# A change to a kernel

A Trainium2 kernel in raw Bass. Each change is traced through the code before it is run; then its result is given, and at the end why.

## The inputs

From the reference program:

~~~python
D_MODEL = 1024
BATCH = 1
SEQ = 256
DEPTH = 1
D_MIX = D_MODEL
D_MLSTM = D_MIX // 2
D_DIFF = D_MIX - D_MLSTM
ML_HEADS = 4
ML_HD = D_MLSTM // ML_HEADS
CONV_W = 4
CHUNK = 128
DA_HEADS = 4
DA_VD = D_DIFF // DA_HEADS
DA_QD = DA_VD // 2
Q_BLOCK = 128
REL_BUCKETS = 32
REL_MAX_DIST = 128
N_GROUPS = 4
EXP_PER_GROUP = 8
N_EXPERTS = N_GROUPS * EXP_PER_GROUP
TOP_K_FINE = 2
D_FF_EXP = 512
EPS = 1e-6
SUBLN_EPS = 1e-5
IN_COLS = 3 * D_MLSTM + 3 * D_DIFF
DEPTH_2 = 2
PLE_DIM = 256
D_FF = 2816
ROPE_THETA = 10000.0
RET_THETA = 10000.0
N_NORMS = 7
A_HEADS = 4
A_DK = 128
A_DV = 128
A_CHUNK = 64
B_Q_HEADS = 8
B_KV_HEADS = 2
B_HEAD_DIM = 64
B_WINDOW = 128
B_BLOCK = 128
C_HEADS = 4
C_DK = 256
C_DV = 512
C_CHUNK = 128
N_EVEN = (DEPTH_2 + 1) // 2
N_ODD = DEPTH_2 // 2
A_KW = A_HEADS * A_DK
A_VW = A_HEADS * A_DV
B_QW = B_Q_HEADS * B_HEAD_DIM
B_KW = B_KV_HEADS * B_HEAD_DIM
EVEN_IN = 2 * A_KW + 2 * A_VW + B_QW + 2 * B_KW
EVEN_OUT = A_VW + B_QW
C_KW = C_HEADS * C_DK
def setup_inputs(seed=0):
    out = dict(first_inputs(seed))
    for name, value in second_inputs(seed + 1).items():
        if name != "x":
            out[name + "_2"] = value
    return out
def setup_inputs(seed=0):
    import zlib
    import numpy as np
    out = dict(_drawn_inputs(seed))
    spreads = {}
    factors = {'b_rg': 3.401,
     'b_re': 3.521,
     'hgrn_lb_2': 6.872,
     'conv_b': 5.058,
     'm_norm_g': 3.312,
     'm_skip': 12.664,
     'da_norm_g': 2.976,
     'norm2_g': 2.815}
    for name, (base, spread) in spreads.items():
        noise = np.random.default_rng([zlib.crc32(name.encode()), seed]).standard_normal(out[name].shape)
        drawn = base * np.exp(spread * noise) if base else spread * noise
        out[name] = __import__('jax').numpy.asarray(drawn.astype(out[name].dtype))
    for name, factor in factors.items():
        out[name] = (out[name] * factor).astype(out[name].dtype)
    return out
~~~

## The kernel

This version passes the check below. Parts that the changes do not touch are left out, as marked.

~~~python
from contextlib import ExitStack
import numpy as np
import concourse.bass as bass
from concourse import mybir
ALU = mybir.AluOpType
ACT = mybir.ActivationFunctionType
F32 = mybir.dt.float32
F32R = mybir.dt.float32r
I32 = mybir.dt.int32
AX = mybir.AxisListType.X
P = 128
T = 256
NT = T // P
D = 1024
KC = D // P
UNIT = 2048
RING = 6
# ... lines 18 to 81 left out
def two_block_kernel(nc, a, out):
# ... lines 83 to 86 left out
    with ctx:
# ... lines 88 to 90 left out
        def sig(name):
            if name not in signals:
                signals[name] = ctx.enter_context(nc.semaphore(name))
            return signals[name]
        ring_at = (nc.sbuf_base + 31) // 32 * 32
        raw = sb("raw", [P, RING, UNIT])
        wl = nc.alloc_sbuf_tensor_at("wl", [P, RING, UNIT], F32R, offset=ring_at)
        wh = sb("wh", [P, RING, UNIT], F32R)
# ... lines 99 to 104 left out
        scr = sb("scr", [P, 2048])
        cA = sb("cA", [P, ALWAYS.shape[1]])
        cB = sb("cB", [P, SECOND.shape[1]])
        gb = sb("gb", [P, D])
        vrow = gb[:, 0:256]
        vcol = sb("vcol", [P, 256])
        sm = sb("sm", [P, 176])
        nrounds_i = sb("nrounds_i", [1, 8], I32)
        acc = ctx.enter_context(nc.psum_tensor("acc", [P, 4, 512], F32))
        pw = ctx.enter_context(nc.psum_tensor("pw", [P, 4, 512], F32))
        def two(ap):
            return ap.rearrange("p (c t) -> p c t", c=2)
# ... lines 117 to 121 left out
        ident = cst("ident")
# ... lines 123 to 183 left out
        junk = arena[:, 4096:6144].rearrange("p (t d) -> p t d", t=NT)
        diag = arena[:, 6144:6400].rearrange("p (t n) -> p t n", t=NT)
# ... lines 186 to 217 left out
            def more(self, name, n=1):
                self.seen[name] = self.seen.get(name, 0) + n
                self.eng.wait_ge(sig(name), self.seen[name])
# ... lines 221 to 236 left out
        def _(sp):
# ... lines 238 to 325 left out
            for u in range(2):
                sp.wait_ge(sig("m_used"), nr * (PAIRS * PU) + ((PAIRS - 1) * PU + M_SLOT.index(u) + 1))
                sp.wait_ge(sig("x_loaded"), 16)
                sp.dma_start(raw[:, u, :].rearrange("p (k n) -> p k n", k=KC), cols_unit(w1, u * FF)).then_inc(sig(f"b_landed{u}"), 16)
# ... lines 330 to 357 left out
            for t in range(NT):
                for half in range(2):
                    sp.wait_ge(sig("out_ready"), 2 * t + half + 1)
                    part = slice(half * 512, (half + 1) * 512)
                    sp.dma_start(out_v[:, t, part], x[:, t, part]).then_inc(sig("out_stored"), 16)
            sp.wait_ge(sig("out_stored"), 64)
        @block.gpsimd
        def _(pool):
# ... lines 366 to 405 left out
            for l in range(2):
# ... lines 407 to 420 left out
                if l == 1:
                    for b in range(8):
                        w.more("out_high")
                        c = (2 * b + 8) % 16
                        pool.tensor_tensor(al[:, c:c + 2, :], two(go[:, b * 512:(b + 1) * 512]),
                                           rd[:, c:c + 2, :], ALU.subtract).then_inc(sig("act_ready"), 1)
# ... lines 427 to 433 left out
        def _(pe):
# ... lines 435 to 530 left out
            for t in range(NT):
                w.more("xn_ready")
                for c in range(KC):
                    last = pe.transpose(turned_at(c, t * P, (t + 1) * P), xn[:, t, c * P:(c + 1) * P], ident)
                    if t == 0 and c == KC - 1:
                        w.more("gain_rows", 32)
                        pe.transpose(acc[:, 2, 0:P], vrow[:, 0:P], ident).then_inc(sig("gains_turned"), 1)
# ... lines 538 to 609 left out
            pe.transpose(acc[:, 0, 0:P], vrow[:, P:2 * P], ident).then_inc(sig("rows_turned"), 1)
# ... lines 611 to 640 left out
            mm(acc[0:NH, 0, T:2 * T], ident[0:2 * NH, NH:2 * NH], both_gates).then_inc(sig("psum_for_dve"), 1)
# ... lines 642 to 825 left out
            pe.sem_inc(sig("b_used"), RING)
# ... lines 827 to 864 left out
            def ffn(l, n, idx):
                u0 = UB[(l, f"ffn{n}")]
                if idx == 0:
                    turn_normed((29, 0))
                    pairs_of("b", u0, 0, arriving=True).then_inc(sig("b_used"), 1)
                    pairs_of("b", u0 + 1, 2).then_inc(sig("b_used"), 1)
                else:
# ... lines 872 to 875 left out
                    pair_tile("b", u0, 1, 2, slots).then_inc(sig("b_used"), 2)
                def step(it, b, last=False):
                    u, n = u0 + 2 + 3 * b, activations(idx, b)
                    by_tile = idx > 0 and b == 0
                    if not by_tile:
                        pe.wait_ge(sig("ff_gate"), it * 2 + n)
                    pairs_of("b", u, 0, it=it, per=6).then_inc(sig("b_used"), 1)
# ... lines 883 to 890 left out
                    pairs_of("b", u + 1, 2, it=it, per=6).then_inc(sig("b_used"), 1)
# ... lines 892 to 904 left out
                if n == 2:
                    w.more("p_loaded", 16)
                    pe.wait_ge(sig("ff_gate"), activations(idx, FB - 1))
# ... lines 908 to 911 left out
                last_rows("b", ((u0 + 31, 10), (u0 + 32, 8)), lambda i: pe.wait_ge(sig("ff_ready"), activations(idx, FB - 2 + i)))
            def ple(l):
                v0 = UB[(l, "ple_proj")]
                def weighted(u, chunk, t, dst, start, stop, halves=(0, 1)):
                    unit_ready("b", u)
                    s = u % RING
                    for kk in range(2):
                        for half in halves:
                            c = kk * D + half * 512
                            last = mm3(dst[:, half, :], ah[:, chunk + kk, tok(t)], al[:, chunk + kk, tok(t)], wh[:, s, c:c + 512],
                                       wl[:, s, c:c + 512], start and kk == 0, stop and kk == 1)
                    return last
                def turn_plain(t):
                    for c in range(KC):
                        last = pe.transpose(plain_turned(t, c), x[:, t, c * P:(c + 1) * P], ident)
# ... lines 927 to 932 left out
                weighted(v0, 12, 1, pw[:, 2:4, :], True, True).then_inc(sig("b_used"), 1)
# ... lines 934 to 948 left out
                last.then_inc(sig("b_used"), 4)
            def even():
# ... lines 951 to 953 left out
                tile_features(u0, 1).then_inc(sig("b_used"), 1)
# ... lines 955 to 967 left out
                def logits(s):
# ... lines 969 to 972 left out
                    for h in (2 * s, 2 * s + 1):
                        rows_ = slice(64 * (h % 2), 64 * (h % 2) + 64)
# ... lines 975 to 978 left out
                def values(s):
                    for h in (2 * s, 2 * s + 1):
                        w.more("weights_ready")
                        for j in range(3):
                            last = pe.transpose(acc[:, h % 2, j * P:(j + 1) * P], swl[h % 2][:, j * P:(j + 1) * P], ident)
# ... lines 984 to 993 left out
                for p in range(1, 11):
# ... lines 995 to 1004 left out
                    last.then_inc(sig("b_used"), 1)
# ... lines 1006 to 1053 left out
            def odd():
                u0 = UB[(1, "mix_in")]
                slots = slice(0, RING, RING - 1)
                turn_tile(0, 2)
                pair_tile("b", u0, 0, 0, slots)
                pair_tile("b", u0, 1, 0, slots).then_inc(sig("b_used"), 2)
                def pairs(h):
# ... lines 1061 to 1064 left out
                    for part, (s0, c0, n) in enumerate(((0, 0, T), (P, T, P))):
# ... lines 1066 to 1080 left out
                def turn_head(h):
# ... lines 1082 to 1084 left out
                    for cc in range(4):
                        for t in range(NT):
                            last = pe.transpose(pw[:, 2 + cc // 2, (cc % 2) * T + t * P:(cc % 2) * T + (t + 1) * P],
                                                oo[:, t * 4 + h, cc * P:(cc + 1) * P], ident)
                        if cc % 2:
                            last.then_inc(sig("ro_turned"), 1)
                def go_unit(p, bank):
                    features("b", u0 + p, bank).then_inc(sig("b_used"), 1)
                for p in range(2, 10):
# ... lines 1094 to 1097 left out
                    pairs_of("b", u0 + p, 2 - 2 * (p % 2)).then_inc(sig("b_used"), 1)
# ... lines 1099 to 1101 left out
                for v in range(1, 4):
                    if v >= 2:
                        w.more("proj_evac")
                    token_pair("b", u0 + 9 + 2 * v, 2 - 2 * (v % 2)).then_inc(sig("b_used"), 2)
# ... lines 1106 to 1148 left out
        def _(act):
            w = Waits(act)
            def split(ep, u, it=0, per=0):
                act.wait_ge(sig(f"{ep}_landed{u % RING}"), 16 * ((per // RING) * it + (u // RING + 1)))
                act.activation(wh[:, u % RING, :], raw[:, u % RING, :], ACT.Copy).then_inc(sig(f"{ep}_hi"), 1)
# ... lines 1154 to 1167 left out
            act.activation(junk1[:, 1, :], x[:, 1, :], ACT.Square, accum_out=sm[:, 11:12]).then_inc(sig("act_step"), 1)
# ... lines 1169 to 1175 left out
            act.activation(wh[:, 0, 0:1024], raw[:, 0, 0:1024], ACT.Copy).then_inc(sig("act_for_dve"), 1)
            act.activation(wh[:, 0, 1024:2048], raw[:, 0, 1024:2048], ACT.Copy).then_inc(sig("a_hi"), 1)
# ... lines 1178 to 1197 left out
            def diff_exps(h):
                w.more("exponents_ready", 2)
                lo = dlog[h % 2]
                for c in range(2):
                    k = 96 + 4 * (h % 2) + c
                    act.activation(lo[:, c, 0:P], lo[:, c, 0:P], ACT.Exp, bias=sm[:, k:k + 1],
                                   accum_out=sm[:, k + 8:k + 9]).then_inc(sig("exponentials"), 1)
                    act.activation(lo[:, c, P:P + T], lo[:, c, P:P + T], ACT.Exp, bias=sm[:, k + 2:k + 3],
                                   accum_out=sm[:, k + 10:k + 11]).then_inc(sig("exponentials"), 1)
# ... lines 1207 to 1239 left out
            act.activation(scr[0:NH, 1024:1280], scr[0:NH, 1280:1536], ACT.Exp, scale=-1.0).then_inc(sig("gate_exp"), 1)
            w.more("gate_exp")
            act.activation(scr[0:NH, 1280:1536], scr[0:NH, 1024:1280], ACT.Ln, bias=1.0).then_inc(sig("act_result"), 1)
            evac_in(5)
            w.more("psum_for_act")
            act.activation(gb[:, :].rearrange("p (b n) -> p b n", b=2), pw[:, 2:4, :], ACT.Copy).then_inc(sig("bias_ready"), 1)
# ... lines 1246 to 1261 left out
            for g in range(2 * NH):
                act.activation(square_out[:, g, :], ob[:, g // NH, g % NH, :], ACT.Square, bias=sm[:, 40 + g:41 + g],
                               accum_out=sm[:, 64 + g:65 + g]).then_inc(sig("squares"), 1)
# ... lines 1265 to 1291 left out
            def sum_root(t, factor=1.0):
                w.more("sum_ready")
                act.activation(sm[:, 12 + t:13 + t], sm[:, 10 + t:11 + t], ACT.Sqrt, scale=factor / D,
                               bias=eps_col(factor)).then_inc(sig("rms_ready"), 1)
            def square_x(t, to=junk):
                for half in range(2):
                    w.more("x_new")
                    part = slice(half * 512, (half + 1) * 512)
                    act.activation(to[:, t, part], x[:, t, part], ACT.Square,
                                   accum_out=sm[:, 152 + 2 * t + half:153 + 2 * t + half]).then_inc(sig("squares"), 1)
                sum_root(t)
            sqrt_table()
            for t in range(NT):
                square_x(t, junk1)
# ... lines 1306 to 1327 left out
                        act.activation(xg_low, pw[:, 2, :], ACT.Copy).then_inc(sig("xg_low"), 1)
                    act.wait_ge(sig("gu_turned"), i * 2 + (e + 1))
                    act.activation(silu_s, gate_T[e], ACT.Silu).then_inc(sig("silu"), 1)
                act.wait_ge(sig("selT_ready"), i + 1)
                act.wait_ge(sig("m_used"), i * PU + PU)
                for half in range(2):
                    act.activation(y_hi[:, half * 512:(half + 1) * 512], pw[:, 1 - half, :], ACT.Copy, scale=slot_gate).then_inc(sig("y_high"), 1)
            pair(0)
# ... lines 1336 to 1348 stand in the diff
            def high_tile(t, chunks, col, spare):
                for c in chunks:
                    if c in (0, 1, 2, 5):
                        w.more("turned")
                    act.activation(ah[:, c, tok(t)], tile_turned(t, c, spare), ACT.Copy, scale=col(c)).then_inc(sig("high"), 1)
            def plain_high_tile(t):
                for c in range(KC):
                    if c % 4 == 0:
                        w.more("turned")
                    act.activation(ah[:, c, tok(t)], plain_turned(t, c), ACT.Copy).then_inc(sig("high"), 1)
            def ffn(l, n, idx):
# ... lines 1360 to 1365 stand in the diff
                    act.activation(g, g, ACT.Silu).then_inc(sig("ff_silu"), 1)
                    act.wait_ge(sig("ff_hid"), it * 2 + activations(idx, b))
                    act.activation(ah[:, 8 + 2 * par:10 + 2 * par, :],
                                   two(scr[:, 1024 + par * 512:1536 + par * 512]), ACT.Copy).then_inc(sig("ff_high"), 1)
                if idx == 0:
                    silu_table()
                def step(it, b):
                    u = u0 + 2 + 3 * b
# ... lines 1374 to 1377 left out
                if idx == 0:
                    step(0, 0)
                else:
                    if idx == 2:
# ... lines 1382 to 1384 left out
                    for t in range(NT):
# ... lines 1386 to 1389 left out
                        act.activation(gate_tok[:, t, :], pw[:, 2 + t, 0:256], ACT.Silu).then_inc(sig("act_for_dve"), 1)
                    split("b", u0 + 4)
                    w.more("psum_for_act")
                    act.activation(ah[:, 8:10, :], two(acc[:, 0, :]), ACT.Copy).then_inc(sig("act_for_dve"), 1)
                step(0, 1)
                with act.Fori(0, 3) as it:
                    for par in range(2):
                        step(it, 2 + par)
# ... lines 1398 to 1402 left out
                if n == 2:
                    w.more("psum_for_act")
                    act.activation(ah[:, 12:14, :], two(pw[:, 0, :]), ACT.Copy).then_inc(sig("high"), 1)
                ahead(u0 + 35, 1)
                residual_rms(u0 + 32, 4.0, n == 1, (lambda c: norm_col(l, 2, c)) if n == 1 else None, 2)
            def residual_rms(u, factor, normed=True, col=None, spare=0):
                sqrt_table()
                for t in range(NT):
                    between = col is not None and t == 1
# ... lines 1412 to 1415 left out
                    for half in range(2):
                        if half == 1:
                            w.more("gained")
                        act.activation(junk[:, t, half * 512:(half + 1) * 512], acc[:, 2 * t + half, :], ACT.Square,
                                       accum_out=sm[:, 152 + 2 * t + half:153 + 2 * t + half]).then_inc(sig("squares"), 1)
                        if between:
                            high_tile(0, (half,), col, spare)
                    sum_root(t, factor)
                    if between:
                        high_tile(0, (2, 3, 4), col, spare)
                    if normed:
                        for half in range(2):
                            square_of_x(t, half)
                            if between and half == 0:
                                high_tile(0, (5, 6, 7), col, spare)
                        sum_root(t)
                if col is not None:
# ... lines 1433 to 1435 left out
            def square_of_x(t, half):
                w.more("x_new")
                part = slice(half * 512, (half + 1) * 512)
                act.activation(junk[:, t, part], x[:, t, part], ACT.Square,
                               accum_out=sm[:, 152 + 2 * t + half:153 + 2 * t + half]).then_inc(sig("squares"), 1)
            def gated_rms(u, col=None):
                for t in range(NT):
# ... lines 1443 to 1445 left out
                    for half in range(2):
                        if t == 1 and half == 0:
                            w.more("psum_for_act")
                        if t == 1 and half == 1:
                            if col is not None:
                                high_tile(0, range(KC), col, 0)
                            used("b", u)
                        act.activation(sg[:, t, half * 512:(half + 1) * 512], acc[:, 2 * t + half, :], ACT.Sigmoid).then_inc(sig("act_for_dve"), 1)
# ... lines 1454 to 1459 left out
                    sum_root(t)
                    if col is not None:
                        for half in range(2):
                            square_of_x(t, half)
                        sum_root(t)
                if col is not None:
                    high_tile(1, range(KC), col, 0)
            def square_of_y(t, half):
                w.more("ple_y")
                act.activation(junk[:, t, half * 512:(half + 1) * 512], sg[:, t, half * 512:(half + 1) * 512], ACT.Square,
                               accum_out=sm[:, 152 + 2 * t + half:153 + 2 * t + half]).then_inc(sig("squares"), 1)
# ... lines 1471 to 1475 left out
            def ple(l):
                w.passed("x_new", 4)
# ... lines 1478 to 1489 left out
            def even():
# ... lines 1491 to 1514 left out
                def exponentials(s):
                    for h in (2 * s, 2 * s + 1):
                        k = 96 + 8 * (h % 2)
                        w.more("exponents_ready")
                        for t, (c0, n) in enumerate(((0, P), (P, T))):
                            e = swl[h % 2][:, c0:c0 + n]
                            act.activation(e, e, ACT.Exp, bias=sm[:, k + t:k + t + 1], accum_out=sm[:, k + 2 + t:k + 3 + t]).then_inc(sig("exponentials"), 1)
# ... lines 1522 to 1556 left out
                for b in range(2):
                    act.activation(ah[:, 8 + 2 * b:10 + 2 * b, :], two(acc[:, 2 + b, :]), ACT.Copy).then_inc(sig("high"), 1)
# ... lines 1559 to 1572 left out
            def odd():
# ... lines 1574 to 1584 left out
                def head_copies(h):
                    w.more("heads_ready")
                    for t in range(NT):
# ... lines 1588 to 1590 left out
                        act.activation(acc[:, 2 + t, :], acc[:, 2 + t, :], ACT.Square, accum_out=sm[:, 136 + g:137 + g]).then_inc(sig("ro_copied"), 1)
                    w.more("ro_copied", 2)
                def out_high(h):
                    for b in (2 * h, 2 * h + 1):
                        w.more("ry", 2)
                        c = (2 * b + 8) % 16
                        act.activation(ah[:, c:c + 2, :], two(go[:, b * 512:(b + 1) * 512]), ACT.Copy).then_inc(sig("out_high"), 1)
# ... lines 1598 to 1638 left out
        def _(dve):
# ... lines 1640 to 1643 left out
            def split(ep, u, it=0, per=0):
                dve.wait_ge(sig(f"{ep}_hi"), per * it + (u + 1))
                dve.tensor_tensor(wl[:, u % RING, :], raw[:, u % RING, :], wh[:, u % RING, :].bitcast(F32),
                                  ALU.subtract).then_inc(sig(f"{ep}_lo"), 1)
            def lows(col, chunks=range(KC)):
                for c in chunks:
# ... lines 1650 to 1653 left out
                    dve.scalar_tensor_tensor(al[:, c, :], turned_at(c), col(c), rd[:, c, :], ALU.mult,
                                             ALU.subtract).then_inc(sig("act_ready"), 1)
            def low_tile(t, chunks, col, spare):
                for c in chunks:
                    if c in (0, 1, 2, 5):
                        w.more("high", 1 if c < 2 else 3)
                    dve.scalar_tensor_tensor(al[:, c, tok(t)], tile_turned(t, c, spare), col(c), rd[:, c, tok(t)], ALU.mult,
                                             ALU.subtract).then_inc(sig("act_ready"), 1)
            def plain_low_tile(t):
                for c in range(KC):
                    if c % 4 == 0:
                        w.more("high", 4)
                    dve.tensor_tensor(al[:, c, tok(t)], plain_turned(t, c), rd[:, c, tok(t)],
                                      ALU.subtract).then_inc(sig("act_ready"), 1)
# ... lines 1668 to 1672 left out
            dve.tensor_tensor_reduce(scr[:, D:2 * D], x[:, 0, :], x[:, 0, :], 1.0 / D, EPS,
                                     ALU.mult, ALU.add, sm[:, 10:11]).then_inc(sig("meansq_ready"), 1)
            dve.wait_ge(sig("meansq_ready"), 1)
            for t in range(NT):
                w.more("rms_ready")
                then(dve.reciprocal(sm[:, 14 + t:15 + t], sm[:, 12 + t:13 + t]))
                dve.tensor_scalar(scr[:, t * D:(t + 1) * D], x[:, t, :], sm[:, 14 + t:15 + t], None, ALU.mult).then_inc(sig("xn_ready"), 1)
# ... lines 1680 to 1682 left out
            w.more("act_for_dve")
            dve.tensor_tensor(wl[:, 0, 0:1024], raw[:, 0, 0:1024], wh[:, 0, 0:1024].bitcast(F32), ALU.subtract).then_inc(sig("dve_for_pe"), 1)
            dve.wait_ge(sig("a_hi"), 1)
            dve.tensor_tensor(wl[:, 0, 1024:2048], raw[:, 0, 1024:2048], wh[:, 0, 1024:2048].bitcast(F32), ALU.subtract).then_inc(sig("a_lo"), 1)
# ... lines 1687 to 1704 left out
            def lam():
                then(dve.tensor_tensor(sm[:, 92:93], sm[:, 90:91], sm[:, 91:92], ALU.subtract))
# ... lines 1707 to 1709 left out
            def gate_rows():
                w.more("psum_for_dve")
                f, g_abs, g_ln, g_i = (scr[0:NH, k:k + T] for k in (768, 1280, 1280, 1536))
                ones_row = scr[0:NH, 1792:2048]
# ... lines 1714 to 1717 left out
                dve.tensor_scalar(g_i, acc[0:NH, 0, 0:T], gbias[0:NH, 0:1], None, ALU.add).then_inc(sig("dve_step"), 1)
                then(dve.tensor_scalar(f, f, 0.0, None, ALU.min), n=2)
                w.more("act_result", 2)
                then(dve.tensor_tensor(f, f, g_ln, ALU.subtract))
                fsum = scr[0:NH, 1024:1280]
                then(dve.tensor_tensor_scan(fsum, ones_row, f, 0.0, ALU.mult, ALU.add))
                then(dve.tensor_tensor(a_row, g_i, fsum, ALU.subtract))
# ... lines 1725 to 1747 left out
            for h in range(NH):
                e = mw[h]
                mrow = acc[:, 2 + h // 2, (h % 2) * T:(h % 2 + 1) * T]
                dve.tensor_scalar(e[:, 0:T], mrow, sm[:, 16 + h:17 + h], 0.0, ALU.subtract, ALU.max).then_inc(sig("dve_step"), 1)
                then(dve.tensor_scalar(e[:, T:T + P], mrow[:, P:T], sm[:, 20 + h:21 + h], 0.0, ALU.subtract, ALU.max), n=2)
                dve.sem_inc(sig("exponents_ready"), 1)
            def diff_max(h):
# ... lines 1755 to 1760 left out
                    dve.scalar_tensor_tensor(lo[:, :, c0:c0 + n], b[:, :, c0:c0 + n], 64 ** -0.5, bias, ALU.mult, ALU.add).then_inc(sig("dve_step"), 1)
                w.more("dve_step", 2)
                dve.sem_inc(sig("pairs_used"), 1)
                for t, (c0, n) in enumerate(((0, P), (P, T))):
                    dve.tensor_reduce(sm[:, k + 2 * t:k + 2 * t + 2], lo[:, :, c0:c0 + n], AX, ALU.max, negate=True).then_inc(sig("exponents_ready"), 1)
            def diff_weights(h):
# ... lines 1767 to 1772 left out
                    dve.tensor_scalar(lo[:, 1, c0:c0 + n], lo[:, 1, c0:c0 + n], sm[:, 113 + 2 * t:114 + 2 * t], None, ALU.mult).then_inc(sig("dve_step"), 1)
# ... lines 1774 to 1776 left out
                for t, (c0, n) in enumerate(((0, P), (P, T))):
                    dve.scalar_tensor_tensor(dmix[:, c0:c0 + n], lo[:, 0, c0:c0 + n], sm[:, 112 + 2 * t:113 + 2 * t],
                                             lo[:, 1, c0:c0 + n], ALU.mult, ALU.subtract).then_inc(sig("dve_step"), 1)
# ... lines 1780 to 1804 left out
            then(dve.reduce_sum(means, obf, AX))
# ... lines 1806 to 1812 left out
            w.more("squares", 8)
# ... lines 1814 to 1826 left out
            def head_rstd(src, eps):
                sq = scr[:, 0:1024].rearrange("p (g d) -> p g d", g=8)
                then(dve.tensor_tensor(sq, src, src, ALU.mult))
                then(dve.reduce_sum(sm[:, 64:72], sq, AX))
# ... lines 1831 to 1840 left out
            def gated_lows(heads):
                for h in heads:
                    w.more("high")
                    dve.scalar_tensor_tensor(al[:, 8 + h, :], y_of(h), 0.5, rd[:, 8 + h, :], ALU.mult,
                                             ALU.subtract).then_inc(sig("act_ready"), 1)
# ... lines 1846 to 1848 left out
                dve.scalar_tensor_tensor(y_of(h), src, small_col(V_MG + h), y_of(h), ALU.mult, ALU.add).then_inc(sig("dve_step"), 1)
# ... lines 1850 to 1867 left out
            for h in range(NH):
                if h % 2 == 0:
                    w.more("high", 2)
                dve.scalar_tensor_tensor(al[:, 12 + h, :], pw[:, h // 2, (h % 2) * T:(h % 2 + 1) * T], sm[:, 93:94],
                                         rd[:, 12 + h, :], ALU.mult, ALU.subtract).then_inc(sig("act_ready"), 1)
# ... lines 1873 to 1876 left out
            def halves(t):
                return [(h, x[:, t, h * 512:(h + 1) * 512]) for h in range(2)]
            def sum_halves(t):
                w.more("squares", 2)
                dve.tensor_tensor(sm[:, 10 + t:11 + t], sm[:, 152 + 2 * t:153 + 2 * t], sm[:, 153 + 2 * t:154 + 2 * t],
                                  ALU.add).then_inc(sig("sum_ready"), 1)
            def rstd(t):
                w.more("rms_ready")
                then(dve.reciprocal(sm[:, 14 + t:15 + t], sm[:, 12 + t:13 + t]))
            w.more("gain_loaded", 16)
            for t in range(NT):
# ... lines 1888 to 1891 left out
                for h, xh in halves(t):
                    dve.tensor_tensor(xh, xh, acc[:, 2 * t + h, :], ALU.add).then_inc(sig("x_new"), 1)
                w.more("x_new", 2)
                sum_halves(t)
                rstd(t)
                for half in range(2):
                    ks_ = slice(4 * half, 4 * half + 4)
                    dve.scalar_tensor_tensor(h2[:, t, ks_, :].rearrange("p k f -> p f k"), x[:, t, :].rearrange("p (f k) -> p f k", k=KC)[:, :, ks_],
                                             sm[:, 14 + t:15 + t], gb[:, :].rearrange("p (f k) -> p f k", k=KC)[:, :, ks_],
# ... lines 1901 to 1907 left out
                dve.tensor_tensor(lr[:, t, :], acc[:, 0, t * 36:(t + 1) * 36], br, ALU.add).then_inc(sig("dve_step"), 1)
# ... lines 1909 to 1913 left out
            def first_max(src, n, top, hot, tie):
                then(dve.tensor_reduce(top, src, AX, ALU.max))
                then(dve.tensor_tensor(hot, src, wide(top, n), ALU.is_equal))
                then(dve.tensor_tensor(hot, hot, tie.unsqueeze(1).broadcast_to([P, NT, n]), ALU.mult))
                then(dve.tensor_reduce(rt[:, 84:86], hot, AX, ALU.max))
# ... lines 1919 to 1923 left out
            then(dve.tensor_tensor(r3(72, 4), lg, wide(gtop, 4), ALU.subtract))
# ... lines 1925 to 1931 left out
            then(dve.reduce_sum(sel8, prod.rearrange("p (t g j) -> p t j g", t=NT, g=4), AX))
# ... lines 1933 to 1937 left out
            then(dve.tensor_tensor(rt[:, 82:84], top2, top1, ALU.subtract))
# ... lines 1939 to 1950 left out
            then(dve.reduce_sum(rt[:, 228:230], r3(72, 4), AX))
# ... lines 1952 to 1958 left out
                dve.scalar_tensor_tensor(pos_all[:, t, 0:32], masks[:, t, :], -BIG, acc[:, 1, t * 32:(t + 1) * 32], ALU.mult, ALU.add).then_inc(sig("dve_step"), 1)
            then(dve.tensor_reduce(rt[:, 256:257], acc[:, 1, 64:96], AX, ALU.max), n=3)
# ... lines 1961 to 1971 left out
                dve.tensor_scalar(pos_all[:, :, r * 32:(r + 1) * 32], pos_all[:, :, 0:32], -float(r * CAP), None, ALU.add).then_inc(sig("dve_step"), 1)
                dve.tensor_copy(gate_all[:, :, r * 32:(r + 1) * 32], gate_all[:, :, 0:32]).then_inc(sig("dve_step"), 1)
                dve.tensor_scalar(rt[:, 256 + r:257 + r], rt[:, 256:257], r * CAP + 0.5, None, ALU.is_gt).then_inc(sig("dve_step"), 1)
            w.more("dve_step", 3 * (ROUNDS - 1))
            then(dve.reduce_sum(rt[:, 260:261], rt[:, 257:256 + ROUNDS], AX))
# ... lines 1977 to 1983 left out
            def pair(i):
# ... lines 1985 to 1993 left out
                dve.wait_ge(sig("silu"), i * 2 + 2)
                dve.tensor_tensor(hid[:, 1, :, :], silu_s, up_T[1], ALU.mult).then_inc(sig("hid_ready"), 1)
                dve.wait_ge(sig("gathered"), i + 2)
                dve.tensor_copy(xg_high, pw[:, 3, :]).then_inc(sig("xg_ready"), 1)
                for half in range(2):
                    dve.wait_ge(sig("y_high"), i * 2 + (half + 1))
                    dve.scalar_tensor_tensor(y_lo[:, half * 512:(half + 1) * 512], pw[:, 1 - half, :], slot_gate,
                                             y_hi[:, half * 512:(half + 1) * 512].bitcast(F32), ALU.mult, ALU.subtract).then_inc(sig("y_ready"), 1)
# ... lines 2002 to 2027 stand in the diff
                    split("b", u + j)
            def normed_half(t, h):
                dve.scalar_tensor_tensor(x[:, t, h * 512:(h + 1) * 512], scr[:, t * D + h * 512:t * D + (h + 1) * 512],
                                         sm[:, 14 + t:15 + t], x[:, t, h * 512:(h + 1) * 512],
                                         ALU.mult, ALU.add).then_inc(sig("x_new"), 1)
            def add_normed(u, normed=True, col=None, spare=0):
                w.more("gain_loaded", 16)
                for t in range(NT):
                    between = col is not None and t == 1
                    if t == 0:
                        w.more("first_tile")
                    else:
                        dve.wait_ge(sig("b_used"), u + 1 + RING)
                    dve.tensor_tensor(scr[:, t * D + 512:(t + 1) * D], acc[:, 2 * t + 1, :], gb[:, 512:D], ALU.mult).then_inc(sig("gained"), 1)
                    w.more("squares")
                    dve.tensor_tensor(scr[:, t * D:t * D + 512], acc[:, 2 * t, :], gb[:, 0:512], ALU.mult).then_inc(sig("dve_step"), 1)
                    if between:
                        low_tile(0, (0,), col, spare)
# ... lines 2046 to 2049 left out
                    w.more("squares")
                    dve.tensor_tensor(sm[:, 10 + t:11 + t], sm[:, 152 + 2 * t:153 + 2 * t], sm[:, 153 + 2 * t:154 + 2 * t],
                                      ALU.add).then_inc(sig("sum_ready"), 1)
                    if between:
                        low_tile(0, (1,), col, spare)
                    rstd(t)
                    normed_half(t, 0)
                    if between:
                        low_tile(0, (2, 3, 4), col, spare)
                    normed_half(t, 1)
                    if between:
                        low_tile(0, (5, 6, 7), col, spare)
                    w.more("x_new", 2)
                    if col is not None and spare == 2 and t == 0:
                        dve.sem_inc(sig("pos_space"), 1)
                    if normed:
                        sum_halves(t)
                        rstd(t)
                        dve.tensor_scalar(diag[:, t, :], ident, sm[:, 14 + t:15 + t], None, ALU.mult).then_inc(sig("diag_ready"), 1)
                    else:
                        dve.sem_inc(sig("dve_for_pe"), 1)
                if col is not None:
                    low_tile(1, range(KC), col, spare)
            def add_gated(normed, col=None, later=None):
# ... lines 2074 to 2095 stand in the diff
                    if normed:
                        w.more("x_new", 2)
                        diagonal(t)
                if col is not None:
                    low_tile(1, range(KC), col, 0)
            def ffn(l, n, idx):
                u0 = UB[(l, f"ffn{n}")]
# ... lines 2103 to 2114 stand in the diff
                    dve.wait_ge(sig("ff_silu"), it * 2 + n)
                    dve.tensor_tensor(hb, g, hb, ALU.mult).then_inc(sig("ff_hid"), 1)
                    dve.wait_ge(sig("ff_high"), it * 2 + n)
                    dve.tensor_tensor(al[:, 8 + 2 * par:10 + 2 * par, :], two(hb),
                                      rd[:, 8 + 2 * par:10 + 2 * par, :], ALU.subtract).then_inc(sig("ff_ready"), 1)
                def step(it, b):
                    u = u0 + 2 + 3 * b
                    split("b", u, it, 6)
                    split("b", u + 1, it, 6)
# ... lines 2124 to 2129 stand in the diff
                    split("b", u0 + 3)
                    for t in range(NT):
                        w.more("act_for_dve")
                        dve.tensor_tensor(hid_rows[:, t, :], gate_tok[:, t, :], pw[:, 2 + t, 256:512], ALU.mult).then_inc(sig("dve_for_pe"), 1)
                    w.more("act_for_dve")
                    dve.tensor_tensor(al[:, 8:10, :], two(acc[:, 0, :]), rd[:, 8:10, :], ALU.subtract).then_inc(sig("dve_for_pe"), 1)
                    split("b", u0 + 4)
                step(0, 1)
                with dve.Fori(0, 3) as it:
                    for par in range(2):
                        step(it, 2 + par)
# ... lines 2141 to 2145 left out
                if n == 2:
                    w.more("high")
                    dve.tensor_tensor(al[:, 12:14, :], two(pw[:, 0, :]),
                                      rd[:, 12:14, :], ALU.subtract).then_inc(sig("act_ready"), 1)
# ... lines 2150 to 2161 left out
            def trig_angles(l, freq):
# ... lines 2163 to 2169 left out
                then(dve.tensor_scalar(k, k, magic, None, ALU.subtract))
# ... lines 2171 to 2181 left out
            def even():
                u0 = UB[(0, "mix_in")]
                split("b", u0 + 2)
                dve.wait_ge(sig("b_used"), u0 + 1 + RING)
                for t in range(NT):
                    dve.reduce_sum(two(arena[:, 3072:3584])[:, :, tok(t)], pw[:, t, :].rearrange("p (m h n) -> p m n h", m=2, h=2),
                                   AX).then_inc(sig("first_evac"), 1)
                trig_angles(0, cst("freq_b"))
                trig_cosines(0)
                dve.tensor_tensor(sm[:, 120:124], vcol[:, P + V_LB:P + V_LB + 4], vcol[:, P + V_LB + 4:P + V_LB + 8], ALU.subtract).then_inc(sig("dve_result"), 1)
# ... lines 2192 to 2197 left out
                    dve.tensor_scalar(fk, fk, -1.0, 1.0, ALU.mult, ALU.add).then_inc(sig("dve_step"), 1)
# ... lines 2199 to 2203 left out
                def remaining_logs():
                    dve.tensor_tensor(kd16, b16[:, :, 63:64].broadcast_to([P, 16, 64]), b16, ALU.subtract).then_inc(sig("dve_result"), 1)
                def decayed():
                    w.more("act_result", 5)
                    dve.tensor_tensor(qs, qs, eb, ALU.mult).then_inc(sig("dve_step"), 1)
                    dve.tensor_tensor(ks, ks, fk, ALU.mult).then_inc(sig("dve_step"), 1)
                    dve.tensor_tensor(kd, kd, fk, ALU.mult).then_inc(sig("dve_step"), 1)
# ... lines 2211 to 2216 left out
                    dve.tensor_tensor(far[2], kd4[:, :, 1, :], by(2), ALU.mult).then_inc(sig("dve_step"), 1)
                    dve.tensor_tensor(far[0], kd4[:, :, 0, :], by(1), ALU.mult).then_inc(sig("dve_step"), 1)
# ... lines 2219 to 2226 left out
                def roped():
                    w.more("psum_for_dve")
                    q_psum = acc[:, 0:2, :].rearrange("p b (c t) -> p (b c) t", c=2)
                    tmp = scr[:, 0:1024]
                    dve.tensor_tensor(v4(tmp, 4), q_psum, over(sin, 4), ALU.mult).then_inc(sig("dve_step"), 1)
                    dve.tensor_tensor(v4(qr, 4), v4(qb, 4), over(cos, 4), ALU.mult).then_inc(sig("dve_step"), 1)
                    dve.tensor_tensor(v4(kr, 2), v4(acc[:, 2, :], 2), over(cos, 2), ALU.mult).then_inc(sig("dve_step"), 1)
                    dve.tensor_tensor(v4(scr[:, 1024:1536], 2), v4(acc[:, 3, :], 2), over(sin, 2), ALU.mult).then_inc(sig("dve_step"), 1)
                    w.more("dve_step", 4)
                    dve.tensor_tensor(qr, qr, tmp, ALU.add).then_inc(sig("dve_step"), 1)
                    dve.tensor_tensor(kr, kr, scr[:, 1024:1536], ALU.add).then_inc(sig("dve_step"), 1)
# ... lines 2238 to 2243 left out
                        dve.tensor_scalar(f, f, sm[:, 128 + h:129 + h], sm[:, 124 + h:125 + h], ALU.mult, ALU.add).then_inc(sig("dve_step"), 1)
                    w.more("dve_step", 4)
                    dve.sem_inc(sig("dve_result"), 1)
                def soft(s):
                    for h in (2 * s, 2 * s + 1):
# ... lines 2249 to 2255 left out
                        for t, (c0, n) in enumerate(((0, P), (P, T))):
                            dve.reduce_max(sm[:, k + t:k + t + 1], lo[:, c0:c0 + n], AX).then_inc(sig("dve_step"), 1)
# ... lines 2258 to 2267 left out
                            dve.tensor_scalar(e, e, sm[:, k + 6 + t:k + 7 + t], None, ALU.mult).then_inc(sig("dve_step"), 1)
# ... lines 2269 to 2303 left out
                for b in range(2):
                    dve.tensor_tensor(al[:, 8 + 2 * b:10 + 2 * b, :], two(acc[:, 2 + b, :]),
                                      rd[:, 8 + 2 * b:10 + 2 * b, :], ALU.subtract).then_inc(sig("act_ready"), 1)
# ... lines 2307 to 2318 left out
                for h in range(NH):
                    w.more("high")
                    dve.tensor_tensor(al[:, h, :], ga[:, h * T:(h + 1) * T], rd[:, h, :], ALU.subtract).then_inc(sig("act_ready"), 1)
                ahead(UB[(0, "ffn2")], 2)
                add_normed(UB[(0, "mix_out")] + 3, col=lambda c: norm_col(0, 4, c))
            def odd():
# ... lines 2325 to 2327 left out
                def turn(c):
                    x1, x2 = (arena[:, (2 * c + k) * T:(2 * c + k + 1) * T] for k in range(2))
                    t1, t2 = scr[:, 512:768], scr[:, 768:1024]
                    dve.tensor_tensor(t1, x2, sin, ALU.mult).then_inc(sig("dve_step"), 1)
                    dve.tensor_tensor(t2, x1, sin, ALU.mult).then_inc(sig("dve_step"), 1)
                    w.more("dve_step", 2)
                    dve.tensor_tensor(x1, x1, cos, ALU.mult).then_inc(sig("dve_step"), 1)
                    dve.tensor_tensor(x2, x2, cos, ALU.mult).then_inc(sig("dve_step"), 1)
                    w.more("dve_step", 2)
                    dve.tensor_tensor(x1, x1, t1, ALU.subtract).then_inc(sig("dve_step"), 1)
                    dve.tensor_tensor(x2, x2, t2, ALU.add).then_inc(sig("dve_step"), 1)
# ... lines 2339 to 2345 left out
                    dve.tensor_tensor(wt[:, 0:T], acc[:, h % 2, 0:T], dec, ALU.mult).then_inc(sig("dve_step"), 1)
                    dve.tensor_tensor(wt[:, T:T + P], acc[:, h % 2, T:T + P], dec[:, 0:P], ALU.mult).then_inc(sig("dve_step"), 1)
# ... lines 2348 to 2360 left out
                def evac_qk(p):
                    dve.wait_ge(sig("b_used"), u0 + p + 1 + RING)
                    c, b = (p - 2) * 512, 2 - 2 * (p % 2)
                    then(dve.reduce_sum(two(arena[:, c:c + 512]), pw[:, b:b + 2, :].rearrange("p m (h t) -> p m t h", h=2), AX))
# ... lines 2365 to 2417 left out
~~~

## The check

Each version is built for the chip and then run in the instruction-level simulator with its race detector on. The run must end, and the outputs must be finite and agree with the reference within bounds. A version can fail by a data race, a semaphore race, a deadlock, NaN or inf, wrong values, a read of memory that it has not written, or a refusal by the build. The simulator fills memory that was never written with NaN and refuses most reads of bytes that still belong to an earlier tile.

## Change 1, to the kernel above

~~~diff
--- before.py
+++ after.py
@@ -1336,13 +1336,25 @@
             with act.Fori(0, nr * PAIRS + (PAIRS - 1)) as q:
                 pair(q + 1)
             act.wait_ge(sig("m_used"), nr * (PAIRS * PU) + PAIRS * PU)
-            split("b", 0)
+            act.wait_ge(sig("b_landed0"), 16)
+            act.activation(wh[:, 0, 0:1024], raw[:, 0, 0:1024], ACT.Copy).then_inc(sig("act_for_dve"), 1)
+            act.activation(wh[:, 0, 1024:2048], raw[:, 0, 1024:2048], ACT.Copy).then_inc(sig("b_hi"), 1)
+            def square_half(t, half):
+                w.more("x_new")
+                part = slice(half * 512, (half + 1) * 512)
+                act.activation(junk[:, t, part], x[:, t, part], ACT.Square,
+                               accum_out=sm[:, 152 + 2 * t + half:153 + 2 * t + half]).then_inc(sig("squares"), 1)
             sqrt_table()
-            for t in range(NT):
-                square_x(t)
-            for t in range(NT):
-                square_x(t)
-            split("b", 1)
+            square_x(0)
+            square_half(1, 0)
+            square_half(1, 1)
+            square_half(0, 0)
+            sum_root(1)
+            square_half(0, 1)
+            square_half(1, 0)
+            sum_root(0)
+            square_half(1, 1)
+            sum_root(1)
             def ahead(u, n):
                 for j in range(n):
                     split("b", u + j)
@@ -1360,6 +1372,7 @@
                 u0 = UB[(l, f"ffn{n}")]
                 if idx == 0:
                     highs(lambda c: norm_col(0, 0, c))
+                    split("b", u0 + 1)
                 def activate(par, it, b):
                     act.wait_ge(sig("ff_gate"), it * 2 + activations(idx, b))
                     g = scr[:, par * 512:(par + 1) * 512]
@@ -2002,26 +2015,40 @@
             pair(0)
             with dve.Fori(0, nr * PAIRS + (PAIRS - 1)) as q:
                 pair(q + 1)
+            def scaled_identity(t):
+                rstd(t)
+                dve.tensor_scalar(diag[:, t, :], ident, sm[:, 14 + t:15 + t], None, ALU.mult).then_inc(sig("diag_ready"), 1)
             def diagonal(t):
                 sum_halves(t)
-                rstd(t)
-                dve.tensor_scalar(diag[:, t, :], ident, sm[:, 14 + t:15 + t], None, ALU.mult).then_inc(sig("diag_ready"), 1)
+                scaled_identity(t)
+            def gained_half(t, h):
+                part = slice(h * 512, (h + 1) * 512)
+                dve.scalar_tensor_tensor(x[:, t, part], x[:, t, part], sm[:, 14 + t:15 + t], gb[:, part],
+                                         ALU.mult, ALU.mult).then_inc(sig("x_new"), 1)
+            w.more("act_for_dve")
+            dve.tensor_tensor(wl[:, 0, 0:1024], raw[:, 0, 0:1024], wh[:, 0, 0:1024].bitcast(F32), ALU.subtract).then_inc(sig("dve_step"), 1)
             for t in range(NT):
                 dve.wait_ge(sig("scattered"), t + 1)
                 for h, xh in halves(t):
                     dve.tensor_tensor(xh, xh, acc[:, 2 * t + h, :], ALU.add).then_inc(sig("x_new"), 1)
             w.more("x_new", 4)
             w.more("gain_loaded", 16)
-            for t in range(NT):
-                sum_halves(t)
-                rstd(t)
-                for h, xh in halves(t):
-                    dve.scalar_tensor_tensor(xh, xh, sm[:, 14 + t:15 + t], gb[:, h * 512:(h + 1) * 512], ALU.mult, ALU.mult).then_inc(sig("x_new"), 1)
+            sum_halves(0)
+            rstd(0)
+            gained_half(0, 0)
+            gained_half(0, 1)
+            sum_halves(1)
+            rstd(1)
+            gained_half(1, 0)
+            sum_halves(0)
+            gained_half(1, 1)
             w.more("x_new", 4)
             dve.sem_inc(sig("gain_free"), 1)
-            for t in range(NT):
-                diagonal(t)
-            split("b", 0)
+            scaled_identity(0)
+            diagonal(1)
+            w.more("dve_step")
+            dve.wait_ge(sig("b_hi"), 1)
+            dve.tensor_tensor(wl[:, 0, 1024:2048], raw[:, 0, 1024:2048], wh[:, 0, 1024:2048].bitcast(F32), ALU.subtract).then_inc(sig("b_lo"), 1)
             w.more("consts", 32)
             def ahead(u, n):
                 for j in range(n):
@@ -2074,22 +2101,31 @@
                 w.passed("first_tile")
                 w.more("gain_loaded", 16)
                 for t in range(NT):
+                    between = t == 1 and col is not None
                     for h in range(2):
-                        if t == 1 and h == 1 and col is not None:
+                        if between and h == 1:
                             split("b", later)
-                            low_tile(0, range(KC), col, 0)
+                            low_tile(0, (0, 1), col, 0)
                         part = slice(h * 512, (h + 1) * 512)
                         w.more("act_for_dve")
                         dve.tensor_tensor(sg[:, t, part], sg[:, t, part], pp[:, t, part], ALU.mult).then_inc(sig("ple_y"), 1)
+                        if between and h == 1:
+                            low_tile(0, (2,), col, 0)
                         w.more("ple_y")
                         dve.tensor_tensor(scr[:, t * D + h * 512:t * D + (h + 1) * 512], sg[:, t, part], gb[:, part], ALU.mult).then_inc(sig("dve_step"), 1)
                     w.more("dve_step", 2)
                     if t == 1:
                         dve.sem_inc(sig("gain_free"), 1)
+                    if between:
+                        low_tile(0, (3,), col, 0)
                     sum_halves(t)
+                    if between:
+                        low_tile(0, (4,), col, 0)
                     rstd(t)
                     for h in range(2):
                         normed_half(t, h)
+                        if between:
+                            low_tile(0, (5,) if h == 0 else (6, 7), col, 0)
                         if not normed:
                             w.more("x_new")
                             dve.sem_inc(sig("out_ready"), 1)
@@ -2103,12 +2139,16 @@
                 if idx == 0:
                     lows(lambda c: norm_col(0, 0, c))
                     split("b", u0 + 1)
+                def gate_sum(par, it, b):
+                    dve.wait_ge(sig("b_used"), it * 6 + (u0 + (3 * b if b else 1) + RING))
+                    dve.reduce_sum(two(scr[:, par * 512:(par + 1) * 512]),
+                                   pw[:, 0:2, :].rearrange("p m (h t) -> p m t h", h=2), AX).then_inc(sig("ff_gate"), 1)
                 def activate(par, it, b):
                     hb = scr[:, 1024 + par * 512:1536 + par * 512]
                     g = scr[:, par * 512:(par + 1) * 512]
                     n = activations(idx, b)
-                    dve.wait_ge(sig("b_used"), it * 6 + (u0 + (3 * b if b else 1) + RING))
-                    dve.reduce_sum(two(g), pw[:, 0:2, :].rearrange("p m (h t) -> p m t h", h=2), AX).then_inc(sig("ff_gate"), 1)
+                    if not (idx == 0 and b == 0):
+                        gate_sum(par, it, b)
                     dve.wait_ge(sig("b_used"), it * 6 + (u0 + (3 * b + 1 if b else 2) + RING))
                     dve.reduce_sum(two(hb), pw[:, 2:4, :].rearrange("p m (h t) -> p m t h", h=2), AX).then_inc(sig("ff_up"), 1)
                     dve.wait_ge(sig("ff_up"), it * 2 + n)
@@ -2124,6 +2164,7 @@
                     activate(b % 2, it, b)
                     split("b", u + 2, it, 6)
                 if idx == 0:
+                    gate_sum(0, 0, 0)
                     step(0, 0)
                 else:
                     split("b", u0 + 2)
~~~

### Trace

1. The diff, in order.
 - ACT, after the expert pairs: `split("b", 0)` becomes a wait on `b_landed0` and two half copies into `wh[:, 0, :]`, signalling `act_for_dve` and `b_hi`. Squares and roots are interleaved through `square_half`, touching `junk`, `sm[:, 152:156]`, `x_new`, `squares`, `sum_ready`.
 - ACT `ffn`, idx 0: `split("b", u0 + 1)` now follows `highs`.
 - DVE, after the pairs: `scaled_identity` and `gained_half` are new. The first half of `wl[:, 0, :]` is subtracted early and signals `dve_step`; the second half comes late and signals `b_lo`. The norm steps are interleaved.
 - DVE `add_gated`: `low_tile` is cut into pieces.
 - DVE `ffn`: `gate_sum` is hoisted for idx 0, b 0.

2. ACT copies. ACT waits `m_used` for all pairs, then `b_landed0 >= 16`. The halves 0:1024 and 1024:2048 cover the unit. One `b_hi` remains, so the count of 1 for unit 0 holds. On DVE `w.more("act_for_dve")` takes the first-half copy, and `dve.wait_ge(sig("b_hi"), 1)` covers the second. Is `wl` slot 0 free of the experts' reads when the early subtract writes it? The copy that releases DVE follows ACT's wait for the full `m_used` count, so the PE pair work is signalled done. This closes.

3. Order of squares. DVE `x_new` increments come as four adds (0,0), (0,1), (1,0), (1,1), then gained halves (0,0), (0,1), (1,0), (1,1). ACT waits one per square in the order 0, 0, 1, 1, 0, 0, 1, 1, with halves 0, 1 each time. They match one to one.
 DVE takes `squares` two at a time: `sum_halves(0)`, `(1)`, `(0)`, then `diagonal(1)`. `sum_ready` feeds `sum_root` for t = 0, 1, 0, 1, and DVE's `rms_ready` users are `rstd(0)`, `rstd(1)`, `rstd(0)` in `scaled_identity`, and `rstd(1)` in `diagonal(1)`. No cyclic wait appears: the second `sum_halves(0)` needs gained (0,0) and (0,1), both issued earlier.

4. Is `sm[:, 152]` rewritten by `square_half(0, 0)` while DVE still sums it? That square waits the fifth `x_new`, from `gained_half(0, 0)`, which follows a `rms_ready` that depends on `sum_ready` from that sum. Closed. The same chain protects 154 and 155 through `gained_half(1, ·)`.

5. The `dve_step` accounting. What does `then` count? Its body is left out, but its uses fix it: in `gate_rows`, `dve.tensor_scalar(g_i, ...).then_inc(sig("dve_step"), 1)` is followed by `then(dve.tensor_scalar(f, ...), n=2)`, and two increments in a loop are followed by `then(..., n=3)`. So `then` adds 1 to `dve_step` and waits for n more than the total already accounted, through `self.seen[name] + n`. An earlier unawaited increment has to be included in n.

6. Now the new block by hand, with S the accounted total before it.
 - The early subtract on `wl[:, 0, 0:1024]` raises `dve_step` to S+1. No wait follows it; seen stays S.
 - `w.more("x_new", 4)`, the gain wait and `sum_halves(0)` do not touch `dve_step`.
 - `rstd(0)`: `then(dve.reciprocal(sm[:, 14 + t:15 + t], ...))` has n = 1. The reciprocal will raise the count to S+2, but the wait is for S+1. The subtract already supplied that.
 - `gained_half(0, 0)` next reads `sm[:, 14 + t:15 + t]` as a per-partition scalar, with nothing waiting on the reciprocal.

7. Does another line order that read? Between the reciprocal and `gained_half(0, 0)` there is only the satisfied wait. `w.more("rms_ready")` stands before the reciprocal and concerns ACT's root. The `w.more("dve_step")` that settles the surplus count stands after `diagonal(1)`, far too late. Program order on the engine does not serve: the Trainium skill's VectorE page says the drain does not make a same-engine read after write safe, and names a `[P,1]` statistic used as the next instruction's scalar operand as read stale. That is exactly this pair.

8. The same shift repeats. `rstd(1)` raises the count to S+3 and waits for S+2, which the first reciprocal meets; `gained_half(1, 0)` then reads `sm[:, 15:16]` unprotected. `scaled_identity(0)` raises to S+4 and waits S+3, then `diag[:, 0, :]` is built from `sm[:, 14:15]`. `diagonal(1)` raises to S+5, waits S+4 and reads `sm[:, 15:16]`. The late wait brings seen to S+5, so later code is balanced again, with no deadlock.

9. Is this a semaphore race instead? All these increments come from one VectorE queue, which the Trainium skill describes as strict FIFO, and the subtract is released long before the reciprocal. The kernel elsewhere waits for the first of several increments by one engine, as with `y_high`. The wait is thus met by a definite increment, simply the wrong one. What is left unordered is the memory access to `sm`.

10. Remaining hunks. ACT's `split("b", u0 + 1)` after `highs` still precedes the `activate` work, and DVE splits that unit after `lows`. `gate_sum(0, 0, 0)` waits `b_used >= u0 + 1 + RING`; PE's gate pairs for unit u0 give it with no need of `step`. It signals `ff_gate` once, since `activate` skips it for idx 0, b 0. In `add_gated` the chunks (0,1), (2), (3), (4), (5), (6,7) cover all eight, and the waits at c = 0, 1, 2, 5 take 1+1+3+3 = 8 `high`. The moved `w.more("ple_y")` still precedes the product with `gb`. No fault shows there.

11. Weighing: the `dve_step` count is off by one on every schedule, and the first consequence is the reciprocal's write of `sm[:, 14:15]` against the scalar read in `gained_half(0, 0)`. The forecast is a data race reported there, before any value comparison. The remaining doubt is only whether the detector orders two neighbouring VectorE instructions, which the kernel's careful use of `then` speaks against.

Verdict before the run: it fails with a data race (chance of passing: 5 in 100).

### Result

The version failed with a data race.

~~~text
RaceCondition: Single-core race (core 0)
READ(sm) without proper synchronization with prior op WRITE(sm) which is DVE instruction #399, but this READ is only synchronized with DVE instructions through #398.
Prior Instruction I-9919 : DVE Reciprocal wait:S[rms_ready]>=5 out=[dt.float32@sm_set+14:[[176, 128], [1, 1]]] in=[dt.float32@sm_set+12:[[176, 128], [1, 1]]]  update:S[dve_step]++1
Current Instruction I-9921 : DVE TensorScalarPtr wait:S[dve_step]>=161 out=[dt.float32@x_set:[[2048, 128], [1, 512]]] in=[dt.float32@x_set:[[2048, 128], [1, 512]], dt.float32@sm_set+14:[[176, 128], [1, 1]], dt.float32@gb_set:[[1024, 128], [1, 512]]] op0=AluOpType.mult reverse0=False op1=AluOpType.mult reverse1=False apply_transpose=False is_tensor_scalar_addr=False is_scalar_tensor_tensor=True is_tensor_tensor_scan=False negate_second_output=False  update:S[x_new]++1
~~~

## Trying a fix

Step 6 found it: I-9919 is the reciprocal of `rstd(0)`, DVE #399; I-9921 is `gained_half(0, 0)`, whose wait for `dve_step` 161 is met by the early subtract. Settling that count before `sum_halves(0)` also cures step 8's pairs and keeps the early subtract.

~~~diff
--- before.py
+++ after.py
@@ -2032,4 +2032,5 @@
                 for h, xh in halves(t):
                     dve.tensor_tensor(xh, xh, acc[:, 2 * t + h, :], ALU.add).then_inc(sig("x_new"), 1)
+            w.more("dve_step")
             w.more("x_new", 4)
             w.more("gain_loaded", 16)
@@ -2047,5 +2048,4 @@
             scaled_identity(0)
             diagonal(1)
-            w.more("dve_step")
             dve.wait_ge(sig("b_hi"), 1)
             dve.tensor_tensor(wl[:, 0, 1024:2048], raw[:, 0, 1024:2048], wh[:, 0, 1024:2048].bitcast(F32), ALU.subtract).then_inc(sig("b_lo"), 1)
~~~

The moved wait takes the subtract's increment before any `then`, so the first reciprocal is awaited at 162 and the later ones follow in step. The total is unchanged, and the subtract needs nothing issued after the wait, so no deadlock arises. The first half of `wl` is still settled before `b_lo`. The remaining risk is a second fault in the pieces of `add_gated`, `gate_sum` or the interleaved squares that the first race hid; their printed counts balance. Chance of passing: 87 in 100.

The patched version passed the check.

The run confirms that settling the subtract's increment before `sum_halves(0)` clears the race and that the printed counts balance; the patched version was not run on a chip. This cures the fault, since each reciprocal is now awaited itself. The subtract stays early, and only its wait moves, from after `diagonal(1)` up to just after the four adds. By what `then` is inferred to do, wrapping the subtract in it, in place of the subtract's own `then_inc` and of the separate `w.more("dve_step")`, should mend it too, with the wait before those adds; that was not run.

## Why change 1 failed

A wait on a cumulative count by itself orders a read after its compute producer only if its target cannot be reached without the producer's increment, that of a later compute instruction or drain in the producer's queue, or one given behind a wait or drain that covers the producer; here every earlier increment from the queue must therefore be counted in that target, either already or through `n`. The rule follows from `more`, which waits for `self.seen[name] + n`; `then`, whose body is left out, must likewise count, as its `n=2` and `n=3` uses imply. Before the change no unaccounted increment stood in front of this block's `rstd` calls in the printed lines.

A chip would likely be harmed too: the Trainium skill's VectorE page reports that a `[P,1]` statistic from `tensor_reduce`, used as the next instruction's scalar operand, is read stale without a semaphore; here a reciprocal stands in its place.

The trace in hindsight. The forecast of the trace was right; steps 6 and 7 decided it.

Step 10 is false in "the moved `w.more("ple_y")`": that line is unchanged context in the diff, and `low_tile(0, (2,), col, 0)` was put before it. The conclusion there does not depend on it. Step 7 goes too far in "exactly this pair": the page measured a statistic from `tensor_reduce`, and here a reciprocal writes it; the forecast does not depend on that.

Step 5 inferred `then` from its uses; the wait value and the `++1` update in the message bear it out. Step 2 rests partly on left-out expert lines. The result settles step 11's doubt: the detector does not take neighbouring VectorE instructions as ordered. The later pairs in step 8 follow from the same count, but no run shows them; the patched version has none of them.

To carry over. When a change adds an increment to a semaphore whose waits count cumulatively, and defers the wait that accounts for it, recount every wait in between: each may be met by the earlier increment and leave its own producer unordered.
